# A change to a kernel

A Trainium2 kernel in raw Bass. Each change is traced through the code before it is run; then its result is given, and at the end why.

## The inputs

From the reference program:

~~~python
D_MODEL = 1024
BATCH = 1
SEQ = 512
DEPTH = 1
CTX_LEN = 256
GRID_W = 64
A_HEADS = 4
A_DK = 128
A_DV = 128
A_KW = A_HEADS * A_DK
A_VW = A_HEADS * A_DV
A_CHUNK = 64
B_WIDTH = 512
HYENA_ORDER = 2
HYENA_SHORT = 3
HYENA_EMB = 33
HYENA_BANDS = (HYENA_EMB - 1) // 2
HYENA_FFN = 64
HYENA_FAST_DECAY = 0.3
HYENA_SLOW_DECAY = 1.5
HYENA_TARGET = 1e-2
HYENA_SHIFT = 0.05
HYENA_L1_EPS = 1e-6
D_FF = 2816
N_MOD = 9
RMS_EPS = 1e-6
COL_V = 0
COL_FFW = COL_V + A_VW
COL_FBW = COL_FFW + A_KW
COL_Q = COL_FBW + A_KW
COL_G = COL_Q + A_KW
COL_HY = COL_G + A_VW
COL_MERGE = COL_HY + 3 * B_WIDTH
IN_COLS = COL_MERGE + 2 * D_MODEL
DEPTH_2 = 2
D_MIX = D_MODEL
HEAD_DIM = 64
CONV_CH = D_MIX // 4
CONV_K = 3
ATT_HEADS = D_MIX // 2 // HEAD_DIM
ATT_KV_HEADS = 2
ATT_GROUP = ATT_HEADS // ATT_KV_HEADS
WINDOW = 128
BLOCK = 128
GLA_HEADS = D_MIX // 4 // HEAD_DIM
GLA_DK = HEAD_DIM
GLA_DV = HEAD_DIM
GLA_RANK = 16
GLA_NORMALIZER = 16.0
GLA_CHUNK = 32
N_MOD_2 = 6
ROPE_BASE = 10000.0
def setup_inputs(seed=0):
    out = dict(first_inputs(seed))
    for name, value in second_inputs(seed + 1).items():
        if name != "x":
            out[name + "_2"] = value
    return out
def setup_inputs(seed=0):
    import zlib
    import numpy as np
    out = dict(_drawn_inputs(seed))
    spreads = {}
    factors = {'ctx': 8.0,
     'c_ctx': 8.0,
     'mod_b': 2.809,
     'hgrn_lb_logits': 8.0,
     'hyena_conv_b': 6.863,
     'hyena_freq1': 5.181,
     'hyena_freq2': 7.065,
     'b_mod_2': 2.707,
     'norm1_g_2': 3.669,
     'norm2_g_2': 18.112,
     'attn_sink_2': 64.0,
     'gla_gate_b_2': 5.022,
     'gla_norm_g_2': 37.866,
     'final_norm_g_2': 21.373}
    for name, (base, spread) in spreads.items():
        noise = np.random.default_rng([zlib.crc32(name.encode()), seed]).standard_normal(out[name].shape)
        drawn = base * np.exp(spread * noise) if base else spread * noise
        out[name] = __import__('jax').numpy.asarray(drawn.astype(out[name].dtype))
    for name, factor in factors.items():
        out[name] = (out[name] * factor).astype(out[name].dtype)
    return out
~~~

## The kernel

This version passes the check below. Parts that the changes do not touch are left out, as marked.

~~~python
import itertools
from contextlib import ExitStack
from contextlib import contextmanager
import numpy as np
import concourse.bass as bass
from concourse import mybir
ALU = mybir.AluOpType
ACT = mybir.ActivationFunctionType
AX = mybir.AxisListType
F32 = mybir.dt.float32
F32R = mybir.dt.float32r
U8 = mybir.dt.uint8
I32 = mybir.dt.int32
P = 128
D = 1024
KC = D // P
# ... lines 17 to 19 left out
CH = P
# ... lines 21 to 27 left out
RING = 4
RAW = 2
NFREQ = 8
# ... lines 31 to 59 left out
        before = dict(self.n)
# ... lines 61 to 71 left out
    def place(self, kind, back=0):
# ... lines 73 to 80 left out
    at = {}
# ... lines 82 to 84 left out
        at[name] = top
# ... lines 86 to 96 left out
def build(nc, ins, out):
    A = memory_map()
    base = (nc.sbuf_base + 31) // 32 * 32
    arena_words = (nc.sbuf_usable_end - base) // 4 - A["arena"]
    with ExitStack() as ctx:
        def at(name, shape, words, dt=F32, parts=P):
            t = nc.alloc_sbuf_tensor_at(name, [parts, *shape], dt, offset=base + 4 * words)
            return t
        def fixed(name, shape, dt=F32, parts=P):
            return at(name, shape, A[name], dt, parts)
        def arena(name, shape, words, dt=F32, parts=P):
            n = int(np.prod(shape)) if dt != U8 else int(np.prod(shape)) // 4
            assert words + n <= arena_words, (name, words, n, arena_words)
            return at(name, shape, A["arena"] + words, dt, parts)
        ident, ones, rot = (fixed(n, [P]) for n in ("ident", "ones", "rot"))
        blk = fixed("blk", [2])
        reset = fixed("reset", [NT])
        masks = fixed("masks", [2, 8, HD], U8)
        amask = fixed("amask", [7 * P])
# ... lines 116 to 125 left out
        lrs32 = at("lrs32", [KC], A["lrs"])
        lrs = (at("lrs_hi", [KC, 32], A["lrs"], F32R), at("lrs_lo", [KC, 32], A["lrs"] + 256, F32R))
        raw = fixed("raw", [RING, D])
        wr_hi = fixed("wr_hi", [RING, D], F32R)
        wr_lo = fixed("wr_lo", [RING, D], F32R)
        H = fixed("H", [KC, NT])
        xx = (fixed("xx_hi", [KC, NX], F32R), fixed("xx_lo", [KC, NX], F32R))
        xc = (fixed("xc_hi", [KC, NCTX], F32R), fixed("xc_lo", [KC, NCTX], F32R))
        xa = (at("xa_hi", [KC, 2, NT // 2], A["xx_hi"], F32R),
              at("xa_lo", [KC, 2, NT // 2], A["xx_hi"] + KC * NT, F32R))
# ... lines 136 to 140 left out
        cb = arena("cb", [2, D], 16896)
        both_squares = (arena("sq_both", [1, NT], 16896), arena("ssq_both", [NT], 17664))
        rstd1 = arena("rstd1", [NX], 15360)
        tile_squares = (arena("sq_tile", [1, NT], 15360), arena("ssq_tile", [NT], 16128))
        merge_squares = (arena("sq_merge", [1, NX], 16384), at("ssq_merge", [NX], A["lrs"]))
        pos_row = at("pos_row", [4, 8], A["lrs"])
# ... lines 147 to 153 stand in the diff
        ssq_first = at("ssq_first", [NT], A["xx_hi"] + 9216 + 2 * NT)
        fk = at("fk", [NX], A["xx_hi"] + 9216 + 3 * NT)
        first_squares = (sq_pair[:, 1:2, :], ssq_first)
# ... lines 157 to 159 left out
        fdft = arena("fdft", [len(FILTER_STEPS), P], 4096)
        fst = arena("fst", [5, 512], 6528)
        ed = (arena("ed0", [2, 2, 512], 9088), at("ed1", [2, 2, 512], A["wr_hi"] + 2 * D))
# ... lines 163 to 165 left out
        fabs = at("fabs", [2, 2, 512], A["wr_lo"])
        fsum = at("fsum", [4, 512], A["wr_lo"] + 2 * D)
        oab = (arena("oab_hi", [8, NX], 0, F32R), arena("oab_lo", [8, NX], 4096, F32R))
        dft = at("dft", [20, P], A["xc_hi"])
        hfold = at("hfold", [2, 256], A["xc_hi"] + 20 * P)
        idft = arena("idft", [9, 258], 8192)
        hyp = at("hyp", [12, NX], A["H"])
        hback = at("hback", [KC, NX], A["xx_hi"])
        hu = at("hu", [4, P], A["lrs"])
# ... lines 175 to 177 left out
        def unit_space(tag, w, toks, nsub):
# ... lines 179 to 185 left out
            ex = (arena(f"{tag}_ex0", [toks], w), arena(f"{tag}_ex1", [toks], w + toks),
                  at(f"{tag}_ex2", [toks], A["raw"] + RAW * D))
# ... lines 188 to 230 left out
        pT = at("pT", [4, 640], A["xx_hi"] + 4 * 648)
        ps = ctx.enter_context(nc.psum_tensor("ps", [P, 4, 1024], F32))
        cb_wide = ps[:, 0:2, :]
# ... lines 234 to 241 left out
        def mslot(s):
            return ps[:, 2 + s, :]
# ... lines 244 to 247 left out
        assert n_tiles % RING == 0 and RING % RAW == 0
# ... lines 249 to 251 left out
        def semaphore(name):
            return ctx.enter_context(nc.semaphore(name))
        tile_hi = semaphore("tile_hi")
        tile_lo = semaphore("tile_lo")
        tile_used = semaphore("tile_used")
# ... lines 257 to 261 left out
        third_landed = semaphore("third_landed")
# ... lines 263 to 266 left out
        mod_used = semaphore("mod_used")
# ... lines 268 to 279 left out
        arg_ready = semaphore("arg_ready")
        sin_ready = semaphore("sin_ready")
        abs_ready, abs_added = semaphore("abs_ready"), semaphore("abs_added")
# ... lines 283 to 288 stand in the diff
        pos_ready = semaphore("pos_ready")
        lf_ready = semaphore("lf_ready")
# ... lines 291 to 333 left out
        landed = [semaphore(f"landed{s}") for s in range(RAW)]
# ... lines 335 to 342 left out
        def pe_tile(pe, tally, groups, order=None, half_done=None):
            s = tile_slot(tally)
            pe.wait_ge(tile_lo, tally.now("tile_used", 1))
# ... lines 346 to 362 left out
        def pe_pair(pe, tally, steps, spans, order):
# ... lines 364 to 368 left out
            for k, t in itertools.product(range(steps), range(2)):
                if k == 0:
                    pe.wait_ge(tile_lo, tally.now("tile_used", t + 1))
# ... lines 372 to 385 left out
        def pe_x_step(pe, tally, k, with_ctx):
            s = tile_slot(tally)
            if k == 0:
                pe.wait_ge(tile_lo, tally.now("tile_used", 1))
# ... lines 390 to 423 left out
        def pe_x_tiles(pe, tally, count, with_ctx, order=None, spans=x_spans):
            for n in range(count):
                pe_tile(pe, tally, [[(k, spans(k, with_ctx)) for k in range(KC)]], order if n == 0 else None)
        def split_tile(act, tally):
# ... lines 428 to 431 left out
            want = 16 * (ahead // RAW + 1)
            if tally.i is not None:
                want = tally.i * (16 * tally.per["tile_used"] // RAW) + want
            act.wait_ge(tile_used, tally.now("tile_used"))
            act.wait_ge(landed[s % RAW], want)
            act.activation(wr_hi[:, s, :], raw[:, s % RAW, :], ACT.Copy).then_inc(tile_hi, 1)
            act.wait_ge(tile_hi, tally.next("tile_hi"))
        def dve_low_tile(dve, tally):
# ... lines 440 to 442 left out
            s = tally.n.get("tile_hi", 0) % RING
            dve.wait_ge(tile_hi, tally.next("tile_hi"))
            dve.tensor_tensor(wr_lo[:, s, :], raw[:, s % RAW, :], wr_hi[:, s, :], ALU.subtract).then_inc(tile_lo, 1)
        def act_proj(act, tally, dst, n, func=ACT.Copy, done=None):
# ... lines 447 to 449 left out
            pieces = dst if isinstance(dst, list) else [(dst, 0, n)]
# ... lines 451 to 459 left out
        def skip_tiles(tally, tiles, groups=None):
            tally.passed("tile_used", tiles)
            tally.passed("group", tiles if groups is None else groups)
        def act_mod_input(act, tally, which):
            act.wait_ge(cb_landed, 16 * (which + 1))
            act.activation(cb[:, :, :], cb[:, :, :], ACT.Silu).then_inc(cb_ready, 1)
            act.wait_ge(cb_ready, which + 1)
# ... lines 467 to 480 stand in the diff
                    ins.then_inc(dve_step, 1)
                    dve.wait_ge(dve_step, tally.next("dve_step"))
                else:
                    ins.then_inc(mod_used, 1)
                    dve.wait_ge(mod_used, tally.next("mod_used"))
        def dve_mod_bias(dve, tally, bias, m, vectors):
            dve.tensor_tensor(mods[:, bass.ds(m, 4), 0:vectors], modacc[:, :, 0:vectors],
                              vecs[:, bass.ds(m + bias, 4)].unsqueeze(2).broadcast_to([P, 4, vectors]), ALU.add
# ... lines 489 to 502 left out
        def pe_spread(pe, tally, first, n, groups=1):
# ... lines 504 to 506 left out
            for c in range(n // P):
                for half in range(groups):
                    k = 2 * (first + c) + half
                    f = slice(half * HD, (half + 1) * HD) if groups == 2 else slice(0, P)
                    last = pe.matmul(m[f, c * P:(c + 1) * P], inv[:, k:k + 1].broadcast_to([P, P // groups]),
                                     ident[:, :], start=True, stop=True)
            last.then_inc(misc_done, 1)
            tally.passed("misc_done")
        def pe_square_sums(pe, tally, squares, n, step=(ssq_step, "ssq_step"), ready=(sq_ready, "sq_ready")):
# ... lines 516 to 520 left out
            for a, b in spans:
                pe.matmul(m[:, a:b], ones[:, :], squares[1][:, a:b], start=True, stop=False)
            pe.wait_ge(ready[0], tally.next(ready[1], KC))
            for a, b in spans:
                last = pe.matmul(m[:, a:b], ones[:, :], squares[0][:, 0, a:b],
# ... lines 526 to 528 left out
        def act_inverse(act, tally, dst, columns, width, done):
            ms = tally.take("misc_done")
            act.wait_ge(misc_done, tally.now("misc_done"))
            act.activation(dst, mslot(ms)[:, 0:columns], ACT.Ln, bias=small[:, 48:49], scale=1.0 / width
                           ).then_inc(misc_free[ms], 1)
            act.wait_ge(misc_free[ms], tally.read("misc_done"))
            act.activation(dst, dst, ACT.Exp, scale=-0.5).then_inc(done[0], 1)
# ... lines 536 to 578 left out
        def act_norm(act, tally, with_ctx, shift=0, final=False, both=False, ffn=False):
# ... lines 580 to 595 left out
            for m in range(KC):
                act.wait_ge(xt_ready, tally.next("xt_ready"))
                dst, dst_ctx = norm_out(0, m, ffn)
# ... lines 599 to 616 left out
        def dve_norm(dve, tally, with_ctx, shift=0, scale=0, gain=None, final=None, both=False, before=None, ffn=False):
# ... lines 618 to 633 left out
            def low(m):
                dve.wait_ge(xhi_ready, tally.next("xhi_ready"))
                high, high_ctx = norm_out(0, m, ffn)
                dst, dst_ctx = norm_out(1, m, ffn)
# ... lines 638 to 693 left out
        def act_ffn(act, tally, with_ctx, both=False):
# ... lines 695 to 730 left out
        def dve_ffn(dve, tally, with_ctx, gate, factor, plan=None, both=False):
# ... lines 732 to 735 left out
            for third, F in enumerate(F_THIRDS):
                vectors = loops[2 * third]
                with dve.Fori(0, F // 2) as i, tally.turns(i, F // 2, tile_used=4, group=4, hhi_ready=2, hid_ready=2, tile_hi=4,
                                                           mod_used=4 if vectors else 0, dve_step=4 * vectors - 3 if vectors else 0):
# ... lines 740 to 765 left out
                vectors = loops[2 * third + 1]
# ... lines 767 to 797 left out
        def dve_residual(dve, tally, slot, m, with_ctx, before=H, wide=False):
# ... lines 799 to 835 left out
        def pe_unit(pe, tally, U, q, k, vt, nsub, toks, ktok_ready, ahead, head):
# ... lines 837 to 879 left out
            for c in range(nch):
                cc = slice(c * CH, (c + 1) * CH)
                at_order = order.index(c)
                for j in range(nsub):
                    f = slice(j * HD, (j + 1) * HD) if nsub == 2 else slice(0, P)
                    last = pe.matmul(m[f, cc], vt(c)[:, f], U["P"][:, j, cc], start=True, stop=False,
                                     skip_group_check=True)
                    if at_order > 0:
                        last = pe.matmul(m[f, cc], U["S"][:, at_order, f], U["eq"][:, cc], start=False, stop=True,
                                         skip_group_check=True)
# ... lines 890 to 892 left out
        def pe_gated_unit(pe, tally, U, vt, toks, ktok_ready, between, head, gate):
# ... lines 894 to 925 left out
            for c in range(nch):
                cc = slice(c * CH, (c + 1) * CH)
                at_order = order.index(c)
                for j in range(2):
                    f = slice(j * HD, (j + 1) * HD)
                    last = pe.matmul(m[f, cc], vt(c)[:, f], U["P"][:, j, cc], start=True, stop=False,
                                     skip_group_check=True)
                    if at_order > 0:
                        last = pe.matmul(m[f, cc], U["S"][:, at_order, f], U["eq"][:, cc], start=False, stop=True,
                                         skip_group_check=True)
# ... lines 936 to 1006 left out
        def act_put(act, tally, U, li, nsub, toks, ms, done, read):
            b, bw, nch = LEVELS[li], U["bw"], toks // CH
            act.wait_ge(misc_done, done)
            for n in range(HD // b):
                keys = slice((2 * n + bw) * b, (2 * n + bw + 1) * b)
                queries = (2 * n + 1 - bw) * b
                dst = U["P"].rearrange("p j (c t) -> p j c t", t=CH)[keys, :, :, queries:queries + b]
# ... lines 1014 to 1020 left out
        def dve_cum(dve, tally, U):
            bw = U["bw"]
            cum, lf = U["cum"][:, :], U["lf"][:, :]
            if not bw:
                dve.tensor_tensor_scan(cum, reset[:, :], lf, 0.0, ALU.mult, ALU.add).then_inc(dve_step, 1)
# ... lines 1026 to 1029 left out
            else:
                fwd = U["ktok"][:, :]
                dve.tensor_tensor_scan(fwd, reset[:, :], lf, 0.0, ALU.mult, ALU.add).then_inc(dve_step, 1)
# ... lines 1033 to 1055 left out
        def dve_unit(dve, tally, U, q, k, nsub, toks, oacc, ahead, head, clear=False):
# ... lines 1057 to 1070 left out
            def put(li):
# ... lines 1072 to 1078 left out
                dst = U["P"].rearrange("p j (c n h b) -> p j c n h b", c=nch, h=2, b=b)[:, :, :, :, 0 if bw else 1, :]
# ... lines 1080 to 1082 left out
                dve.copy_predicated(dst, mk.broadcast_to([P, nsub, nch, HD // b, b]), src).then_inc(misc_free[ms], 1)
# ... lines 1084 to 1099 left out
            for n_, c in enumerate(order[:5]):
                src = add[:, c * P:(c + 1) * P]
                if nsub == 2:
                    src = U["Z"][:, 1, c * P:(c + 1) * P]
                    dve.tensor_tensor(halves(src, HD), halves(add[:, c * P:(c + 1) * P], HD),
                                      blk[:, :].unsqueeze(1).unsqueeze(3).broadcast_to([P, 1, 2, HD]), ALU.mult).then_inc(dve_step, 1)
                    dve.wait_ge(dve_step, tally.next("dve_step"))
                dst = U["S"][:, n_ + 1, :]
# ... lines 1108 to 1156 left out
        def dve_gated_unit(dve, tally, U, q, k, toks, clear, gate, between):
# ... lines 1158 to 1160 left out
            def put(li):
# ... lines 1162 to 1168 left out
                dst = U["P"].rearrange("p j (c n h b) -> p j c n h b", c=nch, h=2, b=b)[:, :, :, :, 0 if bw else 1, :]
# ... lines 1170 to 1172 left out
                dve.copy_predicated(dst, mk.broadcast_to([P, 2, nch, HD // b, b]), src).then_inc(misc_free[ms], 1)
# ... lines 1174 to 1223 left out
        def dve_head_norm(dve, tally, count, n, oacc, gates, w, out_pair, first, gates_ready):
# ... lines 1225 to 1235 left out
            for h in range(count):
                ms = tally.take("misc_done")
                dve.wait_ge(misc_done, tally.now("misc_done"))
                dve.tensor_tensor(gates[:, h, 0:n], gates[:, h, 0:n], mslot(ms)[:, 0:n], ALU.mult
                    ).then_inc(misc_free[ms], 1)
                dve.wait_ge(misc_free[ms], tally.read("misc_done"))
# ... lines 1242 to 1247 stand in the diff
            return FILTER_ORDER.index(name) + 1
        def filter_read(name):
            at_ = FILTER_ORDER.index(name)
            return misc_free[at_ % 2], at_ // 2 + 2
        def pe_filter_slot(pe, name):
            at_ = FILTER_ORDER.index(name)
            pe.wait_ge(misc_free[at_ % 2], at_ // 2 + 1)
            return mslot(at_ % 2)
        def pe_filter_rows(pe, o, t):
            m = pe_filter_slot(pe, f"h{o}{t}")
            for h in range(2):
                f = slice(h * HD, (h + 1) * HD)
                last = pe.matmul(m[:, h * NX:(h + 1) * NX], fh[f, 1, t * P:(t + 1) * P], fw3[f, o, :],
# ... lines 1261 to 1272 stand in the diff
            steps = [(i, src) for i, (c_, src) in enumerate(FILTER_STEPS) if c_ == c]
            for i, (minus, odd, pair) in steps:
                last = pe.matmul(m[:, 0:NX], fdft[:, i, :], folded[o][:, minus, odd, pair, :],
                                 start=(i == steps[0][0]), stop=(i == steps[-1][0]))
            last.then_inc(misc_done, 1)
        def pe_filters(pe, tally):
            m = pe_filter_slot(pe, "z1")
# ... lines 1280 to 1284 left out
            m = pe_filter_slot(pe, "z2")
# ... lines 1286 to 1289 left out
            pe.wait_ge(sin_ready, 2)
            pe.wait_ge(second_landed, 16 * len(second))
            for t in (0, 2, 1, 3):
# ... lines 1293 to 1308 stand in the diff
            for c in range(NFREQ):
# ... lines 1310 to 1315 stand in the diff
        def act_filters(act, tally):
            for dst, src in first_act:
                act.dma_start(dst, src).then_inc(first_landed, 16)
# ... lines 1319 to 1321 left out
            for v in range(2):
                act.activation(cb_wide[:, v, :], cb[:, v, :], ACT.Silu).then_inc(cb_wide_ready, 1)
# ... lines 1324 to 1326 left out
            def absolute(q):
                o, pair = q // 2, q % 2
                if q:
# ... lines 1330 to 1336 stand in the diff
                act.activation(folded[o][0:1, 1, 1, 0, :], ed[0][0:1, 1, 0, :], ACT.Copy).then_inc(row_ready, 1)
            def split(s):
                act.wait_ge(landed[s % RAW], 16 * (s // RAW + 1))
                act.activation(wr_hi[:, s, :], raw[:, s % RAW, :], ACT.Copy).then_inc(tile_hi, 1)
                act.wait_ge(tile_hi, tally.next("tile_hi"))
# ... lines 1342 to 1347 left out
            def freq(o, c):
                st = fst[:, c % 4, :]
                name = f"d{o}{c}"
                src = mslot(filter_place(name))[:, 0:NX]
                freed, read = filter_read(name)
                act.wait_ge(misc_done, filter_done(name))
                if stores[c % 4]:
                    act.wait_ge(k_stored[c % 4], stores[c % 4])
                if c == 0:
                    if stores[4]:
                        act.wait_ge(k_stored[4], stores[4])
                    act.activation(fst[:, 4, :], src, ACT.Copy).then_inc(act_step, 1)
                    act.wait_ge(act_step, tally.next("act_step"))
                if c == 4:
                    act.activation(fst[0:1, 4, :], src[0:1, :], ACT.Copy).then_inc(act_step, 1)
                    act.wait_ge(act_step, tally.next("act_step"))
                act.activation(st, src, ACT.Copy).then_inc(freed, 1)
                act.wait_ge(freed, read)
                if c == 4:
                    act.activation(fst[0:1, 0, :], fzero[0:1, :], ACT.Copy).then_inc(act_step, 1)
                    act.wait_ge(act_step, tally.next("act_step"))
                    act.dma_start(kdram[2 * NFREQ + o, :, :], fst[:, 4, :]).then_inc(k_stored[4], 16)
                    stores[4] += 16
# ... lines 1371 to 1403 stand in the diff
            tally.passed("sin_ready", 2)
            tally.passed("pos_ready", KC)
            tally.passed("ssq_step", KC)
            tally.passed("sq_ready", KC)
        def pool_filters(pool):
            pool.memset(ssq_first[:, :], 0.0).then_inc(ssq_step, 1)
            def pairs(q):
                o, pair = q // 2, q % 2
                for t in (pair, 2 + pair):
                    pool.wait_ge(*filter_read(f"h{o}{t}"))
                if q == 2:
# ... lines 1415 to 1423 stand in the diff
                pool.wait_ge(pairs_ready, 2 * q + 2)
                for i, op in enumerate((ALU.add, ALU.subtract)):
                    nc.gpsimd.tensor_tensor(folded[o][:, i, :, pair, :], ed[q % 2][:, :, 0, :], ed[q % 2][:, :, 1, :],
                                            op).then_inc(folded_ready[o], 1)
            def positions(m):
                place = (pos_row[:, m, :].unsqueeze(2) if m < 4 else pos_col[:, m - 4, :].unsqueeze(1))
                grid = H[:, m, 0:NX].rearrange("p (r c) -> p r c", c=64)
                nc.gpsimd.tensor_tensor(grid, grid, place.broadcast_to([P, 8, 64]), ALU.add).then_inc(pos_ready, 1)
            pairs(0)
            fold(0)
# ... lines 1434 to 1444 stand in the diff
                pool.wait_ge(sq_ready, m + 1)
                nc.gpsimd.tensor_tensor(ssq_first[:, :], ssq_first[:, :], sq_pair[:, m % 2, :], ALU.add
# ... lines 1447 to 1449 left out
            pool.wait_ge(tile_lo, 2)
            for s in (2, 3):
                pool.wait_ge(tile_hi, s + 1)
                nc.gpsimd.tensor_tensor(wr_lo[:, s, :], raw[:, s % RAW, :], wr_hi[:, s, :],
                                        ALU.subtract).then_inc(tile_lo, 1)
        def dve_filters(dve, tally):
# ... lines 1456 to 1458 left out
            def argument(layer):
# ... lines 1460 to 1463 left out
                dve.tensor_scalar(x, mslot(filter_place(name))[:, 0:NX], vecs[:, hy0 + 2 * layer:hy0 + 2 * layer + 1],
# ... lines 1465 to 1473 left out
                                             op0=ALU.mult, op1=ALU.add).then_inc(dve_step, 1)
                    dve.wait_ge(dve_step, tally.next("dve_step"))
# ... lines 1476 to 1494 stand in the diff
                dve.wait_ge(abs_ready, 2 * q + 2)
                if q == 2:
                    dve.wait_ge(misc_done, filter_done("a0"))
                dve.tensor_tensor(fsum[:, 2 * (q % 2):2 * (q % 2) + 2, :], fabs[:, :, 0, :], fabs[:, :, 1, :], ALU.add
                                  ).then_inc(abs_added, 1)
                dve.wait_ge(abs_added, q + 1)
            def fold(q):
                dve.wait_ge(pairs_ready, 2 * q + 2)
# ... lines 1503 to 1505 left out
            def gains(o):
                name = f"a{o}"
                freed, read = filter_read(name)
                dve.wait_ge(misc_done, filter_done(name))
                norms = hy_skip[:, 4 * o:4 * o + 4]
                dve.tensor_scalar(norms, mslot(filter_place(name))[:, 0:8:2], 1e-6, None, ALU.add).then_inc(freed, 1)
                dve.wait_ge(freed, read)
                dve.reciprocal(hy_gain[:, 4 * o:4 * o + 4], norms).then_inc(dve_step, 1)
                dve.wait_ge(dve_step, tally.next("dve_step"))
                dve.tensor_tensor(norms, norms, vec("hy_bias", 4 * o, 4), ALU.mult).then_inc(dve_step, 1)
                dve.wait_ge(dve_step, tally.next("dve_step"))
            def low(s):
                dve.wait_ge(tile_hi, s + 1)
                dve.tensor_tensor(wr_lo[:, s, :], raw[:, s % RAW, :], wr_hi[:, s, :], ALU.subtract).then_inc(tile_lo, 1)
            argument(0)
            dve.wait_ge(cb_wide_ready, 2)
            vector(0)
            argument(1)
# ... lines 1524 to 1549 stand in the diff
            tally.passed("misc_done", len(FILTER_ORDER))
        def pe_values(pe, tally, count, vt, order=None):
            pe_pair(pe, tally, KC, lambda k: x_spans(k, True), order)
            for h in range(1, count + 1):
                if 1 < h < count:
                    pe_x_tiles(pe, tally, 1, True)
                if h:
# ... lines 1557 to 1561 left out
                    for c in range(ALLCH):
                        last = pe.transpose(m[:, c * P:(c + 1) * P], vt[:, (h - 1) % 2, c * P:(c + 1) * P],
                                            ident[:, :])
                    last.then_inc(misc_done, 1)
                    tally.passed("misc_done")
        def act_values(act, tally, count, vt):
            m0 = tally.n.get("misc_done", 0)
# ... lines 1569 to 1630 left out
        def act_hgrn(act, tally):
# ... lines 1632 to 1666 left out
            act.dma_start(dft[:, :, :], ins["dft_fold"]).then_inc(dft_landed, 16)
# ... lines 1668 to 1832 left out
        def dve_conv1(dve, tally, g, j, done):
            c = 4 * j + g
            src, dst = hyp[:, 3 * g + j, :], hvs[g % 2][:, j, :]
# ... lines 1836 to 1838 left out
            dve.scalar_tensor_tensor(out=dst[:, 1:NX], in0=src[:, 0:NX - 1], scalar=vec("conv_w", c),
                                     in1=dst[:, 1:NX], op0=ALU.mult, op1=ALU.add).then_inc(dve_step, 1)
            dve.wait_ge(dve_step, tally.next("dve_step"))
            dve.scalar_tensor_tensor(out=dst[:, 0:NX - 1], in0=src[:, 1:NX], scalar=vec("conv_w", 24 + c),
                                     in1=dst[:, 0:NX - 1], op0=ALU.mult, op1=ALU.add).then_inc(done[0], 1)
# ... lines 1844 to 2041 left out
        def act_gla(act, tally, layer, toks):
# ... lines 2043 to 2059 left out
            def soft(u, place, count):
# ... lines 2061 to 2063 left out
                act.activation(x, U["lf"][:, :], ACT.Abs).then_inc(act_step, 1)
# ... lines 2065 to 2111 left out
        def dve_gla(dve, tally, layer, toks):
# ... lines 2113 to 2146 left out
            dve.tensor_copy(blkf[:, :].rearrange("p (h f) -> p h f", h=2),
                            blk[:, :].unsqueeze(2).broadcast_to([P, 2, HD])).then_inc(dve_step, 1)
# ... lines 2149 to 2245 left out
        def pe_rope(pe, tally, src, back):
# ... lines 2247 to 2250 left out
            pe.matmul(m[:, 0:NX], rot[:, :], src[:, 0:NX], start=True, stop=True).then_inc(misc_done, 1)
            tally.passed("misc_done")
        def pe_attention(pe, tally, toks):
# ... lines 2254 to 2317 left out
            pairs = len(items) // 2
# ... lines 2319 to 2370 left out
        def dve_attention(dve, tally, layer, toks):
            skip_tiles(tally, 2)
            dve.wait_ge(rope_landed, 16 * (layer + 1))
            def rotate(dst, src, n, back=1):
# ... lines 2375 to 2380 left out
                dve.tensor_tensor(dst[:, 0:NX], src[:, 0:NX], rope[:, 0, :], ALU.mult).then_inc(dve_step, 1)
# ... lines 2382 to 2459 left out
        def dve_out2(dve, tally, with_ctx):
# ... lines 2461 to 2465 left out
            dve.wait_ge(tile_lo, tally.n["tile_hi"])
# ... lines 2467 to 2475 left out
        block = ctx.enter_context(nc.Block())
        first_act = [(fw1[:, :], ins["fw1"]), (fw2[:, :], ins["fw2"])]
# ... lines 2478 to 2488 stand in the diff
                sp.dma_start(dst, src).then_inc(first_landed, 16)
            def load_tile(t):
# ... lines 2491 to 2510 stand in the diff
                    sp.wait_ge(cb_free, free)
                with sp.Fori(turn, turn + turns) as i:
                    for s in range(RING):
                        sp.wait_ge(tile_lo, i * RING + (s - 1))
                        sp.dma_start(raw[:, s % RAW, :],
                                     ins["stream"][bass.ds(i * RING + s, 1)].rearrange("a p n -> (a p) n")
                                     ).then_inc(landed[s % RAW], 16)
                        if mods_too:
                            j = i * RING + (mod_at - RING * turn + s)
                            sp.wait_ge(mod_used, j - 1)
                            sp.dma_start(raw[:, RAW + s % 2, :],
                                         ins["mod_stream"][bass.ds(j, 1)].rearrange("a p n -> (a p) n")
# ... lines 2523 to 2525 left out
            assert turn * RING == n_tiles and mod_at == ins["mod_stream"].shape[0]
            for m in range(KC):
                sp.wait_ge(final_ready, KC + m + 1)
                sp.dma_start(out[m], H[:, m, 0:NX]).then_inc(out_landed, 16)
            sp.wait_ge(out_landed, 16 * KC)
            for s in range(5):
                sp.wait_ge(k_stored[s], K_STORED[s])
        @block.gpsimd
        def _(pool):
            pool_filters(pool)
            for at in MIX2_FIRST:
                pool.wait_ge(tile_lo, at + RING)
                with pool.Fori(at // RING + 1, (at + MIX2_TILES) // RING + 1) as i:
                    for s in range(RING):
                        pool.wait_ge(tile_hi, i * RING + s + 1)
                        nc.gpsimd.tensor_tensor(wr_lo[:, s, :], raw[:, s % RAW, :], wr_hi[:, s, :],
                                                ALU.subtract).then_inc(tile_lo, 1)
# ... lines 2543 to 2616 left out
        def _(dve):
# ... lines 2618 to 2625 left out
                dve.memset(small[:, 56 + j:57 + j], 0.0).then_inc(place, 1)
            dve.wait_ge(first_landed, 16 * len(first))
            for stage in STAGES:
# ... lines 2629 to 2634 stand in the diff
                elif stage == "block1_ffn1":
                    dve_norm(dve, tally, True, 0, 1, ffn=True)
                    dve.wait_ge(tile_lo, RING)
# ... lines 2638 to 2678 left out
K_STORED = (64, 64, 64, 64, 32)
EVEN_SUM, EVEN_DIFF, ODD_SUM, ODD_DIFF = (0, 0), (1, 0), (0, 1), (1, 1)
FILTER_STEPS = tuple((c, (*kind, pair)) for c, kinds in enumerate((
# ... lines 2682 to 2688 stand in the diff
def _tiles(w):
    n = w.shape[1] // P
    return w.reshape(KC, P, n, P).transpose(2, 1, 0, 3).reshape(n, P, D)
def _mod_tiles(w):
    return w.T.reshape(-1, P, D)
def _ffn_tiles(gate, up, down):
    out = []
    at = 0
    g, u = _tiles(gate), _tiles(up)
    for F in F_THIRDS:
        d = down[at * P:(at + F) * P].reshape(F, P, KC, P).transpose(2, 1, 0, 3).reshape(KC, P, F * P)
        t = np.concatenate([np.stack([g[at:at + F], u[at:at + F]], 1).reshape(2 * F, P, D),
                            np.pad(d, ((0, 0), (0, 0), (0, D - F * P)))], 0)
# ... lines 2702 to 2707 left out
def _tables():
    t = {}
    eye = np.eye(P, dtype=np.float32)
    t["ident"], t["ones"] = eye, np.ones((P, P), np.float32)
    idx = np.arange(P)
    t["blk"] = (idx[:, None] // HD == np.arange(2)[None, :]).astype(np.float32)
# ... lines 2714 to 2719 left out
    t["rot"] = r
    t["reset"] = np.broadcast_to((np.arange(NT) % CH != 0).astype(np.float32), (P, NT)).copy()
# ... lines 2722 to 2733 left out
    t["amask"] = am.reshape(P, 7 * P)
    grid = 64
    rows_ = NX // grid
    quarter = D // 4
# ... lines 2738 to 2760 left out
    S = -np.sin(a)
# ... lines 2762 to 2813 left out
def kernel(**inputs):
# ... lines 2815 to 2835 left out
    for layer in range(2):
        wi = x["w_in_2"][layer]
        ci, cb, cc = wi[:, 0:256], wi[:, 256:512], wi[:, 512:768]
# ... lines 2839 to 2874 left out
    arrays["mod_stream"] = np.concatenate([_mod_tiles(x["mod_w"][0]), *(_mod_tiles(x["w_mod_2"][i]) for i in range(2))])
# ... lines 2876 to 2893 left out
~~~

## The check

Each version is built for the chip and then run in the instruction-level simulator with its race detector on. The run must end, and the outputs must be finite and agree with the reference within bounds. A version can fail by a data race, a semaphore race, a deadlock, NaN or inf, wrong values, a read of memory that it has not written, or a refusal by the build. The simulator fills memory that was never written with NaN and refuses most reads of bytes that still belong to an earlier tile.

## Change 1, to the kernel above

~~~diff
--- before.py
+++ after.py
@@ -147,7 +147,9 @@
         pos_col = at("pos_col", [4, 64], A["lrs"] + 32)
         fw3 = at("fw3", [2, 512], A["xx_hi"])
         fh = at("fh", [2, NX], A["xx_hi"] + 1024)
-        fa = at("fa", [2, 2, 512], A["xx_hi"] + 2048)
+        fa = at("fa0", [2, 2, 512], A["xx_hi"] + 2048), at("fa1", [2, 2, 512], A["raw"])
+        early_mods = (raw[:, RAW, :], raw[:, RAW + 1, :], at("early2", [D], A["wr_hi"]), at("early3", [D], A["wr_hi"] + D),
+                      at("late2", [D], A["xx_hi"] + 2048), at("late3", [D], A["xx_hi"] + 2048 + D))
         fwin = at("fwin", [4, 2, 512], A["xx_hi"] + 4096)
         mod_out = at("mod_out", [D], A["xx_hi"] + 8192)
         sq_pair = at("sq_pair", [2, NT], A["xx_hi"] + 9216)
@@ -283,6 +285,8 @@
         pairs_ready, row_ready = semaphore("pairs_ready"), semaphore("row_ready")
         folded_ready = semaphore("folded0_ready"), semaphore("folded1_ready")
         cb_wide_ready = semaphore("cb_wide_ready")
+        early_landed = [semaphore(f"early_landed{s}") for s in range(4)]
+        tables_landed = semaphore("tables_landed")
         lb_in = semaphore("lb_in")
         lb_exp = semaphore("lb_exp")
         f_ready = semaphore("f_ready")
@@ -467,14 +471,16 @@
         def act_mod_load(act, tally, which):
             act.wait_ge(cb_free, which)
             act.dma_start(cb[:, :, :], ins["cb"][min(which, 1)]).then_inc(cb_landed, 16)
-        def dve_mod_tile(dve, tally, j, vectors, product, factors=cb):
+        def dve_mod_tile(dve, tally, j, vectors, product):
             place = tally.place("mod_used")
-            want = 16 * (tally.n.get("mod_used", 0) // 2 + 1)
+            want = 16 * (tally.n.get("mod_used", 0) // 2 + 1 - NFREQ)
             if tally.i is not None:
                 want = tally.i * (16 * tally.per["mod_used"] // 2) + want
             dve.wait_ge(mod_landed[place], want)
+            dve_mod_products(dve, tally, raw[:, RAW + place, :], cb, j, vectors, product)
+        def dve_mod_products(dve, tally, tile, factors, j, vectors, product):
             for v in range(vectors):
-                ins = dve.tensor_tensor_reduce(out=product, in0=raw[:, RAW + place, :], in1=factors[:, v, :],
+                ins = dve.tensor_tensor_reduce(out=product, in0=tile, in1=factors[:, v, :],
                                                scale=1.0, scalar=0.0, op0=ALU.mult, op1=ALU.add,
                                                accum_out=modacc[:, j, v:v + 1])
                 if v < vectors - 1:
@@ -1242,6 +1248,9 @@
                 if h:
                     low(h - 1)
             low(count - 1)
+        def early_mod(j):
+            place = early_mods[j % 4 + (2 if j % 4 >= 2 and j >= NFREQ else 0)]
+            return place[:, :]
         def filter_place(name):
             return FILTER_ORDER.index(name) % 2
         def filter_done(name):
@@ -1261,12 +1270,13 @@
                                  start=True, stop=True)
             last.then_inc(misc_done, 1)
         def pe_filter_sums(pe, o):
-            pe.wait_ge(abs_added, 2 * o + 2)
             m = pe_filter_slot(pe, f"a{o}")
-            for g in range(4):
-                for i in range(4):
+            for i in range(4):
+                if i % 2 == 0:
+                    pe.wait_ge(abs_added, 2 * o + i // 2 + 1)
+                for g in range(4):
                     last = pe.matmul(m[:, 2 * g:2 * g + 2], fsum[:, i, g * P:(g + 1) * P], ones[:, 0:2],
-                                     start=(i == 0), stop=(i == 3))
+                                     start=(i == 0 and g == 0), stop=(i == 3), skip_group_check=True)
             last.then_inc(misc_done, 1)
         def pe_filter_freq(pe, o, c):
             m = pe_filter_slot(pe, f"d{o}{c}")
@@ -1293,16 +1303,14 @@
                 pe_filter_rows(pe, 0, t)
             for t in (0, 2):
                 pe_filter_rows(pe, 1, t)
+            pe_filter_sums(pe, 0)
+            for t in (1, 3):
+                pe_filter_rows(pe, 1, t)
             pe.wait_ge(third_landed, 16 * len(third))
-            pe_filter_sums(pe, 0)
             pe.wait_ge(folded_ready[0], 4)
-            for c in range(4):
+            for c in range(NFREQ):
                 if c == 2:
                     pe.wait_ge(row_ready, 2)
-                pe_filter_freq(pe, 0, c)
-            for t in (1, 3):
-                pe_filter_rows(pe, 1, t)
-            for c in range(4, NFREQ):
                 pe_filter_freq(pe, 0, c)
             pe_filter_sums(pe, 1)
             pe.wait_ge(folded_ready[1], 4)
@@ -1310,6 +1318,7 @@
                 if c == 2:
                     pe.wait_ge(row_ready, 4)
                 pe_filter_freq(pe, 1, c)
+            pe.wait_ge(tables_landed, 16 * len(tables))
             tally.passed("misc_done", len(FILTER_ORDER))
             tally.passed("sin_ready", 2)
             pe.wait_ge(mod_used, 2 * NFREQ)
@@ -1330,7 +1339,7 @@
                     act.wait_ge(abs_added, q)
                 for i, t in enumerate((pair, 2 + pair)):
                     act.wait_ge(*filter_read(f"h{o}{t}"))
-                    act.activation(fabs[:, i, :, :], fa[:, i, :, :], ACT.Abs).then_inc(abs_ready, 1)
+                    act.activation(fabs[:, i, :, :], fa[q % 2][:, i, :, :], ACT.Abs).then_inc(abs_ready, 1)
             def first_rows(o):
                 act.wait_ge(folded_ready[o], 2)
                 act.activation(folded[o][0:1, 0, 1, 0, :], ed[0][0:1, 1, 1, :], ACT.Copy).then_inc(row_ready, 1)
@@ -1371,33 +1380,32 @@
                 act.dma_start(kdram[2 * c + o, :, :], st).then_inc(k_stored[c % 4], 16)
                 stores[c % 4] += 16
             sine(0)
-            for dst, src in third:
+            for dst, src in third[:3]:
                 act.dma_start(dst, src).then_inc(third_landed, 16)
             sine(1)
             act.wait_ge(cb_wide_ready, 2)
             act_mod_input(act, tally, 0)
             absolute(0)
             absolute(1)
+            absolute(2)
             first_rows(0)
-            absolute(2)
+            absolute(3)
+            for c in range(NFREQ):
+                freq(0, c)
+            first_rows(1)
+            act.wait_ge(mod_used, NFREQ)
             split(0)
             split(1)
-            for c in range(4):
-                freq(0, c)
-            absolute(3)
-            for c in range(4, NFREQ):
-                freq(0, c)
             square(0)
             square(1)
-            first_rows(1)
             act.wait_ge(folded_ready[1], 4)
             act.wait_ge(misc_done, filter_done("a1"))
             for c in range(NFREQ):
                 freq(1, c)
                 if c + 2 < KC:
                     square(c + 2)
-                if c in (2, 4):
-                    split(2 + c // 4)
+                if c in (4, 6):
+                    split(c // 2)
             act.preload_act_table_set(LOG_EXP)
             tally.passed("misc_done", len(FILTER_ORDER))
             tally.passed("arg_ready", 2)
@@ -1415,9 +1423,10 @@
                     pool.wait_ge(row_ready, 2)
                 if q == 3:
                     pool.wait_ge(folded_ready[0], 4)
+                rows = fa[q % 2]
                 dst = ed[q % 2]
                 for i, op in enumerate((ALU.add, ALU.subtract)):
-                    nc.gpsimd.tensor_tensor(dst[:, i, :, :], fa[:, :, 0, :], fa[:, :, 1, :], op
+                    nc.gpsimd.tensor_tensor(dst[:, i, :, :], rows[:, :, 0, :], rows[:, :, 1, :], op
                                             ).then_inc(pairs_ready, 1)
             def fold(q):
                 o, pair = q // 2, q % 2
@@ -1434,11 +1443,9 @@
             pairs(1)
             fold(1)
             pairs(2)
+            pairs(3)
             pool.wait_ge(third_landed, 16 * len(third))
-            for m in range(4):
-                positions(m)
-            pairs(3)
-            for m in range(4, KC):
+            for m in range(KC):
                 positions(m)
             pool.wait_ge(ssq_step, 1)
             for m in range(KC - 1):
@@ -1476,19 +1483,20 @@
                 dve.tensor_scalar(x, x, PI_F, -PI_F, ALU.min, ALU.max).then_inc(arg_ready, 1)
                 dve.wait_ge(arg_ready, tally.next("arg_ready"))
             def vector(j):
-                dve_mod_tile(dve, tally, j % 4, 2, mod_out[:, :], cb_wide)
+                dve.wait_ge(early_landed[j % 4], 16 * (j // 4 + 1))
+                dve_mod_products(dve, tally, early_mod(j), cb_wide, j % 4, 2, mod_out[:, :])
                 if j % 4 == 3:
                     dve_mod_bias(dve, tally, bias, j - 3, 2)
             def windows(q):
                 o, pair = q // 2, q % 2
-                if q:
-                    dve.wait_ge(pairs_ready, 2 * q)
-                    dve.wait_ge(abs_ready, 2 * q)
+                if q >= 2:
+                    dve.wait_ge(pairs_ready, 2 * q - 2)
+                    dve.wait_ge(abs_ready, 2 * q - 2)
                 for i, t in enumerate((pair, 2 + pair)):
                     name = f"h{o}{t}"
                     freed, read = filter_read(name)
                     dve.wait_ge(misc_done, filter_done(name))
-                    dve.tensor_tensor(fa[:, i, :, :], mslot(filter_place(name)).rearrange("p (h n) -> p h n", h=2),
+                    dve.tensor_tensor(fa[q % 2][:, i, :, :], mslot(filter_place(name)).rearrange("p (h n) -> p h n", h=2),
                                       fwin[:, t, :, :], ALU.mult).then_inc(freed, 1)
                     dve.wait_ge(freed, read)
             def add_absolute(q):
@@ -1524,26 +1532,25 @@
             dve.wait_ge(second_landed, 16 * len(second))
             vector(1)
             windows(0)
+            windows(1)
             vector(2)
+            add_absolute(0)
+            windows(2)
+            add_absolute(1)
             vector(3)
-            windows(1)
-            add_absolute(0)
+            gains(0)
             vector(4)
-            add_absolute(1)
-            windows(2)
-            gains(0)
+            windows(3)
             vector(5)
-            vector(6)
             add_absolute(2)
             fold(2)
-            windows(3)
-            vector(7)
             add_absolute(3)
+            vector(6)
             fold(3)
+            for j in range(7, 10):
+                vector(j)
             low(0)
             low(1)
-            vector(8)
-            vector(9)
             gains(1)
             for j in range(10, 2 * NFREQ):
                 vector(j)
@@ -2478,11 +2485,11 @@
         first_sp = [(fz[:, :], ins["fz"]), (vecs[:, :], ins["vecs"])]
         first = first_sp + first_act
         cb_first = (cb[:, :, :], ins["cb"][0])
-        second = [(fw3[:, :, :], ins["fw3"]), (fwin[:, :, :, :], ins["fwin"])]
+        second = [(fw3[:, :, :], ins["fw3"]), (fwin[:, :, :, :], ins["fwin"]), (ones[:, :], ins["ones"])]
         third = [(H[:, :, :], ins["h"]), (pos_row[:, :, :], ins["pos_row"]), (pos_col[:, :, :], ins["pos_col"]),
-                 (ones[:, :], ins["ones"]), (fdft[:, :, :], ins["dft"]), (ident[:, :], ins["ident"]),
-                 (blk[:, :], ins["blk"]), (rot[:, :], ins["rot"]), (reset[:, :], ins["reset"]),
-                 (amask[:, :], ins["amask"])]
+                 (fdft[:, :, :], ins["dft"])]
+        tables = [(ident[:, :], ins["ident"]), (blk[:, :], ins["blk"]), (rot[:, :], ins["rot"]),
+                  (reset[:, :], ins["reset"]), (amask[:, :], ins["amask"])]
         @block.sync
         def _(sp):
             for dst, src in first_sp:
@@ -2491,20 +2498,33 @@
                 sp.dma_start(raw[:, t % RAW, :], ins["stream"][t]).then_inc(landed[t % RAW], 16)
             def load_mod(j):
                 sp.dma_start(raw[:, RAW + j % 2, :], ins["mod_stream"][j]).then_inc(mod_landed[j % 2], 16)
-            load_mod(0)
-            load_mod(1)
+            def load_early_mod(j):
+                sp.dma_start(early_mod(j), ins["mod_stream"][j]).then_inc(early_landed[j % 4], 16)
+            load_early_mod(0)
+            load_early_mod(1)
             for dst, src in second:
                 sp.dma_start(dst, src).then_inc(second_landed, 16)
-            for j in range(2, 2 * NFREQ):
-                sp.wait_ge(mod_used, j - 1)
-                load_mod(j)
-                if j == 5:
+            load_early_mod(2)
+            load_early_mod(3)
+            for dst, src in third[3:]:
+                sp.dma_start(dst, src).then_inc(third_landed, 16)
+            for j in range(4, 2 * NFREQ):
+                sp.wait_ge(mod_used, j - 3)
+                if j == 10:
+                    sp.wait_ge(pairs_ready, 6)
+                    sp.wait_ge(abs_ready, 6)
+                load_early_mod(j)
+                if j == 8:
+                    for dst, src in tables:
+                        sp.dma_start(dst, src).then_inc(tables_landed, 16)
+                if j == 10:
+                    sp.wait_ge(pairs_ready, 8)
+                    sp.wait_ge(abs_ready, 8)
                     load_tile(0)
                     load_tile(1)
-                if j == 11:
-                    for t in (2, 3):
-                        sp.wait_ge(tile_lo, t - 1)
-                        load_tile(t)
+            for t in (2, 3):
+                sp.wait_ge(tile_lo, t - 1)
+                load_tile(t)
             mod_at, turn = 2 * NFREQ, 1
             for turns, mods_too, free in TURNS:
                 if free:
@@ -2629,6 +2649,7 @@
                 if stage == "filters":
                     dve_filters(dve, tally)
                     dve.wait_ge(third_landed, 16 * len(third))
+                    dve.wait_ge(tables_landed, 16 * len(tables))
                     tally.passed("tile_hi", RING)
                     tally.passed("ssq_step", KC)
                     tally.passed("sq_ready", KC)
@@ -2682,7 +2703,7 @@
     (EVEN_SUM,), (EVEN_SUM, EVEN_DIFF), (ODD_DIFF,), (ODD_DIFF,),
     (EVEN_DIFF, EVEN_SUM), (EVEN_DIFF,), (ODD_SUM,), (ODD_SUM,)))
     for kind in kinds for pair in range(1 if c == 1 and kind == EVEN_DIFF else 2))
-FILTER_ORDER = ("z1", "z2", "h00", "h02", "h01", "h03", "h10", "h12", "a0", "d00", "d01", "d02", "d03", "h11", "h13",
+FILTER_ORDER = ("z1", "z2", "h00", "h02", "h01", "h03", "h10", "h12", "a0", "h11", "h13", "d00", "d01", "d02", "d03",
                 "d04", "d05", "d06", "d07", "a1", "d10", "d11", "d12", "d13", "d14", "d15", "d16", "d17")
 FILTER_TOKENS = np.concatenate([np.arange(256), [256], np.arange(511, 256, -1)])
 ATT_SCALE = HD ** -0.5
~~~

### Trace

1. The hunks, in order.
- `fa` becomes a pair: fa0 at xx_hi+2048, fa1 at raw+0, 2048 words each. `early_mods` adds wr_hi+0, wr_hi+1024, xx_hi+2048 and xx_hi+3072.
- New semaphores are `early_landed[4]` and `tables_landed`.
- `dve_mod_tile` lowers its want by NFREQ, and its products are split out.
- `early_mod` maps j to a buffer.
- `pe_filter_sums` makes i the outer loop, with one start and waits per half.
- PE order: a0, h11, h13, d00..d07; a `tables_landed` wait at the end.
- ACT: `third[:3]`, `fa[q % 2]`, and moved absolute, first_rows, split and square.
- Pool: `rows`, with `pairs(3)` before all positions.
- DVE: `vector`, the `windows` waits and a new sequence.
- Lists: `ones` moves to second, five tables get their own list, and SP issues its loads anew. FILTER_ORDER changes.

2. FILTER_ORDER against PE. The indices are z1 0, z2 1, h00 2, h02 3, h01 4, h03 5, h10 6, h12 7, a0 8, h11 9, h13 10, d00..d07 11..18, a1 19, d10..d17 20..27. PE issues rows (0; 0,2,1,3), rows (1; 0,2), sums 0, rows (1; 1,3), eight freqs, sums 1, eight freqs: the same order. h13 is in slot 0 after a0, so it needs `gains(0)`, which stands before `windows(3)` on DVE. h11 is in slot 1 after h12, freed by `windows(2)`. a1 is in slot 1 after d06, freed by ACT. d11 needs `gains(1)`. Each slot has one freeing increment per name, so the counts at//2+1 and at//2+2 hold.

3. Sums in PSUM. The first matmul, g=0 i=0, has start and writes columns 0:2. Does g=1, i=0 without start add stale data? The Trainium skill's page on PSUM says a first_mm matmul clears the bits of the whole 2 KiB bank on the written quadrants, and a matmul without it overwrites where the bit is clear. Columns 2:8 are in the same bank, so i=0 overwrites and i=1..3 add. No other start falls inside the group. i=0,1 read `fsum[:, 0:2]` after abs_added 1 (or 3 for o=1); i=2,3 read the other half after 2 (or 4). `add_absolute(2)` overwrites half 0 only after misc_done a0, and `add_absolute(3)` follows on the same queue.

4. fa buffers. `windows(0)` and `windows(1)` are first writers of fa0 and fa1. `windows(2)` writes fa0: it waits for pairs_ready 2 and abs_ready 2, so both q=0 readers are done. `windows(3)` waits for 4 and 4, the q=1 readers. Readers wait on `filter_read` of both names, so each reads written data. fabs is still single: `absolute(q)` waits for abs_added q.

5. ed and folded. `pairs(2)` rewrites ed0 after row_ready 2. `pairs(3)` rewrites ed1 after folded_ready[0] 4. `fold(2)` on DVE waits for pairs_ready 6, `fold(3)` for 8. `first_rows(1)` reads ed0, which nothing rewrites after q=2. The placement of folded is left out.

6. Does raw slot 0 or 1 receive a tile while fa1 lives? SP waits for `pairs_ready, 8` and `abs_ready, 8` before `load_tile(0)`; all q=3 readers are then done.

7. Early buffers. j=2,3,6,7 use wr_hi slots 0,1; ed1 occupies slots 2,3. `split(0)` writes wr_hi slot 0 after `act.wait_ge(mod_used, NFREQ)`, so vectors 0..7 are consumed. j=10,11,14,15 use fa0's words; load 10 waits for pairs_ready 6 and abs_ready 6, which is q=2, the last use of fa0. A reload of j waits for mod_used j-3, so vector j-4 is consumed: j=4 waits for 1, j=9 for 6, j=15 for 12. Each `early_landed[j % 4]` has one load in flight, and its want 16*(j//4+1) is 16, 32, 48, 64.

8. Late buffers against the xx_hi outputs of the norm: ACT writes those after `xt_ready`, which DVE's norm must give once `dve_filters`, with vector(15), is over. PE also waits for mod_used 16.

9. Main mod stream. mod_used is 16 on entry, so want is 16*(8+1-8)=16 for place 0, the first increment of mod_landed[0] now that no early load uses it. SP's j=16 waits for mod_used 15; slot 2 was last read by vector 12. The cut of 8 per place matches the eight removed loads.

10. Tiles 2 and 3. SP loads them after j=15, with tile_lo 1 and 2 from `low(0)` and `low(1)`. `split(2)` comes at c=4 and `split(3)` at c=6, after folded_ready[1] 4 (ed1 free) and misc_done a1 (fsum free). Pool's wr_lo[2] write, over fsum, waits for tile_hi 3 and so inherits that order. `low(0)` overwrites fabs after `add_absolute(3)` has completed with its wait.

11. Is there a cycle of waits? DVE `add_absolute(1)` needs abs_ready 4; ACT `absolute(1)` needs abs_added 1, already given. ACT `absolute(2)` needs `windows(2)` and abs_added 2; both precede vector(3). `pairs(2)` needs row_ready 2, after `absolute(2)`. `add_absolute(2)` needs abs_ready 6, already reachable. `absolute(3)` needs abs_added 3 and `windows(3)`. SP at j=10 needs only these, and vectors up to 9 are loaded earlier. `low(0)` needs `split(0)`, hence the freqs of o=0 (third landed, folded, row_ready 2), `first_rows(1)` (`fold(2)`, earlier on DVE), mod_used 8 (vector 7, before `low(0)`) and tile 0. `split(2)` at c=4 needs SP past j=15, hence vector(11), after `gains(1)`; a1 needs only abs_added 4 and the freqs of o=0. No cycle appears.

12. Positions now wait for `pairs(3)`; `square(0)` on ACT comes after `first_rows(1)`, and Pool's `pairs(3)` waits for no square. The two wait chains stay acyclic.

13. DMA lists. third_landed comes from ACT (3) and SP (1); every printed wait is for the full 64, which no subset can meet. `ones` is covered by PE's second_landed wait of 48 before any row. ident, blk, rot, reset and amask are waited for by PE after the filters and by DVE after `dve_filters`; no printed filter instruction reads them. fdft is guarded by the third wait before the first freq.

14. Operands. `tensor_tensor_reduce` takes one SBUF tile and cb_wide in PSUM, a single PSUM input, both from partition 0. Pool reads fa0/fa1 in SBUF. No region grows the space; five semaphores are added.

15. Weighing. No fault was found. The riskiest new access is DMA load 10 into fa0's bytes, closed by `sp.wait_ge(pairs_ready, 6)` with `sp.wait_ge(abs_ready, 6)`; next is `split(0)` over wr_hi, closed by `act.wait_ge(mod_used, NFREQ)`. What remains is the unseen placement of folded and the left-out readers of the tables. The version is expected to pass.

Verdict before the run: it passes the check (chance of passing: 86 in 100).

### Result

The version passed the check. It also gave the right result on a Trainium2 chip.

## Why change 1 passed

A near version deadlocked:

~~~text
DeadlockException: Deadlock detected!
simulate(): machine quiescent with 14 timeline(s) still parked — deadlock:
  Core 0: PE waits for ACT, ACT waits for DVE, DVE waits for PE.
  The program has branches, so an instruction said to be still to come may never run.
  Core 0: PE is stuck at I-872 (Matmult, kernel.py:1269): misc_free0 (Sem195) is 5 and must be >= 6. ACT I-13039 (Activation, kernel.py:1373) would add 1, but comes 6 instructions after I-13028, where ACT is stuck; 172 more instructions would add to it.
[cut]
~~~

From that version to this one:

~~~diff
--- before.py
+++ after.py
@@ -1539,7 +1539,7 @@
             add_absolute(1)
             vector(3)
+            gains(0)
             vector(4)
             windows(3)
-            gains(0)
             vector(5)
             add_absolute(2)
~~~

The order most easily broken is that of PSUM slot 0. In the new `FILTER_ORDER`, "a0" is index 8 and "h13" index 10, so both use that slot. `pe_filter_slot` makes "h13" wait for `misc_free[0]` at 10//2+1 = 6. The increment from 5 to 6 is "a0"'s `then_inc(freed, 1)` inside `gains(0)` on DVE. `windows(3)`, on the same in-order DVE queue, waits for `misc_done` to reach "h13"'s 11. So `gains(0)` must come before `windows(3)`; the passing code has it right after `vector(3)`. That rule comes from the code, and the message agrees.

The near version differs only in placing `gains(0)` after `windows(3)`. PE then stops at I-872 with `misc_free0` 5 where 6 is needed. DVE sits in `windows(3)` waiting for PE, and ACT waits for DVE, likely at the first wait of `absolute(3)`, for `abs_added` 3, which `add_absolute(2)` gives only after `windows(3)`. The message names ACT I-13039 as an increment still to come. That one likely belongs to a later `freq`; the missing one is DVE's in `gains(0)`. `gains(0)` itself needs only "a0", whose sums wait for `abs_added` 1 and 2, and both are given before `vector(3)`.

The trace in hindsight. Step 2 decided it: "h13 is in slot 0 after a0, so it needs `gains(0)`, which stands before `windows(3)` on DVE" is the exact order the near version breaks. Step 11 did not repeat that edge in its search for cycles.

Step 11 is false in "SP at j=10 needs only these": SP also waits there for `mod_used` 10-3 = 7, given by `vector(6)`, whose load came earlier, so no cycle follows.

Step 8 rested on left-out norm lines. The placement of folded and the later readers of the tables were left open; the pass in the simulator and the right result on the chip show no fault from them in those runs.

To carry over. When a change reorders names that share alternating PSUM slots, find for each name the engine call that frees its predecessor in the slot, and check that this call is queued before any call on that engine that waits for the name itself.
